# A change to a kernel

A Trainium2 kernel in raw Bass. Each change is traced through the code before it is run; then its result is given, and at the end why.

## The inputs

From the reference program:

~~~python
D_MODEL = 1024
BATCH = 1
SEQ = 256
DEPTH = 2
N_MIXERS = 2
MIX_WIDTH = D_MODEL
MEM_TOKENS = 256
MEM_HEADS = 4
MEM_WIDTH = MIX_WIDTH // 4
MEM_HEAD_DIM = MEM_WIDTH // MEM_HEADS
MAIN_WIDTH = MIX_WIDTH - MEM_WIDTH
ML_HEADS = 4
ML_HEAD_DIM = MAIN_WIDTH // ML_HEADS
ML_CHUNK = 64
CONV_WIDTH = 4
MLA_HEADS = 6
MLA_NOPE = 128
MLA_ROPE = 64
MLA_QK = MLA_NOPE + MLA_ROPE
MLA_V = MAIN_WIDTH // MLA_HEADS
Q_LORA = 384
KV_LORA = 128
ROPE_THETA = 10000.0
Q_BLOCK = 128
D_FF = 3584
N_EXPERTS = 8
TOP_K = 2
EPS = 1e-6
ML_IN = 4 * MAIN_WIDTH + 2 * ML_HEADS + MEM_WIDTH
MLA_IN = Q_LORA + KV_LORA + MLA_ROPE + MEM_WIDTH
kernel_name = "hybrid_mlstm_mla_memory_moe"
_drawn_inputs = setup_inputs
def setup_inputs(seed: int = 0) -> dict:
    key = jax.random.key(seed)
    ks = iter(jax.random.split(key, 48))
    f32 = jnp.float32
    nrm = lambda shape, fan_in: jax.random.normal(next(ks), shape, f32) * fan_in ** -0.5
    gain = lambda n: 1.0 + 0.02 * jax.random.normal(next(ks), (n,), f32)
    x = jax.random.normal(next(ks), (BATCH, SEQ, D_MODEL), f32)
    mem = jax.random.normal(next(ks), (BATCH, MEM_TOKENS, D_MODEL), f32)
    offset = jax.random.randint(next(ks), (BATCH, 1), 0, 1024, dtype=jnp.int32)
    positions = offset + jnp.arange(SEQ, dtype=jnp.int32)[None, :]
    return {
        "x": x, "mem": mem, "positions": positions,
        "mem_norm": gain(D_MODEL), "w_mem_kv": nrm((D_MODEL, 2 * MEM_WIDTH), D_MODEL),
        "ln_mix0": gain(D_MODEL), "w_in0": nrm((D_MODEL, ML_IN), D_MODEL),
        "conv_w0": nrm((CONV_WIDTH, 2 * MAIN_WIDTH), CONV_WIDTH),
        "b_i0": 0.1 * jax.random.normal(next(ks), (ML_HEADS,), f32),
        "b_f0": 3.0 + 0.1 * jax.random.normal(next(ks), (ML_HEADS,), f32),
        "h_norm0": gain(ML_HEAD_DIM), "mq_norm0": gain(MEM_HEAD_DIM), "mk_norm0": gain(MEM_HEAD_DIM),
        "w_out0": nrm((MIX_WIDTH, D_MODEL), MIX_WIDTH),
        "ln_ffn0": gain(D_MODEL), "w_gate0": nrm((D_MODEL, D_FF), D_MODEL),
        "w_up0": nrm((D_MODEL, D_FF), D_MODEL), "w_down0": nrm((D_FF, D_MODEL), D_FF),
        "ln_mix1": gain(D_MODEL), "w_in1": nrm((D_MODEL, MLA_IN), D_MODEL),
        "cq_norm1": gain(Q_LORA), "ckv_norm1": gain(KV_LORA),
        "w_uq1": nrm((Q_LORA, MLA_HEADS * MLA_QK), Q_LORA),
        "w_ukv1": nrm((KV_LORA, MLA_HEADS * (MLA_NOPE + MLA_V)), KV_LORA),
        "q_norm1": gain(MLA_QK), "k_norm1": gain(MLA_QK),
        "mq_norm1": gain(MEM_HEAD_DIM), "mk_norm1": gain(MEM_HEAD_DIM),
        "w_out1": nrm((MIX_WIDTH, D_MODEL), MIX_WIDTH),
        "ln_ffn1": gain(D_MODEL), "w_router1": nrm((D_MODEL, N_EXPERTS), D_MODEL),
        "we_gate1": nrm((N_EXPERTS, D_MODEL, D_FF), D_MODEL),
        "we_up1": nrm((N_EXPERTS, D_MODEL, D_FF), D_MODEL),
        "we_down1": nrm((N_EXPERTS, D_FF, D_MODEL), D_FF),
    }
def setup_inputs(seed=0):
    import zlib
    import numpy as np
    out = dict(_drawn_inputs(seed))
    spreads = {}
    factors = {'mem_norm': 3.296,
     'b_i0': 64.0,
     'mq_norm0': 8.0,
     'mk_norm0': 4.388,
     'ln_mix1': 3.004,
     'cq_norm1': 4.691,
     'ckv_norm1': 3.122,
     'q_norm1': 2.763,
     'k_norm1': 4.873,
     'mq_norm1': 8.0,
     'mk_norm1': 8.0,
     'ln_ffn1': 4.959}
    for name, (base, spread) in spreads.items():
        noise = np.random.default_rng([zlib.crc32(name.encode()), seed]).standard_normal(out[name].shape)
        drawn = base * np.exp(spread * noise) if base else spread * noise
        out[name] = __import__('jax').numpy.asarray(drawn.astype(out[name].dtype))
    for name, factor in factors.items():
        out[name] = (out[name] * factor).astype(out[name].dtype)
    return out
~~~

## The kernel

This version passes the check below. Parts that the changes do not touch are left out, as marked.

~~~python
from contextlib import ExitStack
import concourse.bass as bass
from concourse import mybir
F32 = mybir.dt.float32
F32R = mybir.dt.float32r
I32 = mybir.dt.int32
ALU = mybir.AluOpType
ACT = mybir.ActivationFunctionType
AX = mybir.AxisListType.X
P = 128
EPS = 1e-6
ROPE_THETA = 10000.0
# ... lines 13 to 32 left out
):
    _, S, D = x.shape
    TB = S // P
    KD = D // P
    MH = 4
# ... lines 38 to 54 left out
    FC = 512
# ... lines 56 to 62 left out
    HALF_SLOTS = P // 2
# ... lines 64 to 67 left out
    with ExitStack() as ctx:
        sem_of = {}
        def sem(name):
            if name not in sem_of:
                sem_of[name] = ctx.enter_context(nc.semaphore(name))
            return sem_of[name]
        def sb(name, shape, dt=F32, scope=ctx):
            return scope.enter_context(nc.sbuf_tensor(name, shape, dt))
        B = [ctx.enter_context(nc.psum_tensor(f"bank{i}", [P, 512], F32)) for i in range(8)]
# ... lines 77 to 80 left out
        xT_hi = sb("xT_hi", [P, KD, S], F32R)
        xT_lo = sb("xT_lo", [P, KD, S], F32R)
        xr = sb("xr", [P, TB, D])
# ... lines 84 to 86 left out
        before = sb("before", [P, P])
# ... lines 88 to 91 left out
        gains = sb("gains", [P, P])
# ... lines 93 to 100 left out
        kmT = sb("kmT", [P, 2, S])
# ... lines 102 to 104 left out
        rows, at = {}, 0
# ... lines 106 to 110 left out
        G = {name: a for name, (a, _) in rows.items()}
        y = xr
        qmT = sb("qmT", [P, 2, S])
# ... lines 114 to 151 left out
        with part:
# ... lines 153 to 158 left out
            xg = sb("xg", [P, D], scope=part)
# ... lines 160 to 183 left out
        x_rows = nc.dram_tensor("x_rows", [S + P, D], F32, kind="Internal").ap()
# ... lines 185 to 187 left out
        flat3 = lambda t: t.rearrange("p a b -> p (a b)")
        pT = flat(qS[:, :, :, :]).rearrange("p (h c) -> p h c", h=AH)
        mem_rows = (flat3(decay[:, :, :])[:, 0:D], late[:, :])
        kmTs_0, kmTs_1 = km[:, :, :], c1[:, 0, :].rearrange("p (a s) -> p a s", a=2)
        pm = lambda t, hd: flat3(xr[:, :, :])[:, (t * MH + hd) * S:(t * MH + hd + 1) * S]
        by_block = lambda ap: ap.rearrange("p (t s) -> p t s", t=TB)
        pmT_0 = lambda hd: by_block(flat3(og[:, :, :])[:, hd * 512:(hd + 1) * 512] if hd < 3 else late[:, 0:512])
        pmT_1 = lambda hd: xr[:, :, hd * S:(hd + 1) * S]
# ... lines 196 to 215 left out
        first, chunks = chunks, chunks_b
# ... lines 217 to 228 left out
        sizes = {i: s for i, (s, _) in enumerate(first)} | {C_IN1 + i: s for i, (s, _) in enumerate(chunks)}
        straight = {i: v for i, (_, v) in enumerate(first)} | {C_IN1 + i: v for i, (_, v) in enumerate(chunks)}
# ... lines 231 to 245 left out
        back_bank = lambda half, t: B[(6, 0)[half] + t]
        scattered_before = lambda u: 32 + 16 * u + 16 * sum(v < u for v in NARROW_UNITS)
        xT = (xT_hi, xT_lo)
        wS = (w_hi, w_lo)
# ... lines 250 to 255 stand in the diff
        F = lambda ap: ap.bitcast(F32)
        raw_here = [sem(f"raw_here{i}") for i in range(RAW_SLOTS)]
        hi_ready, lo_ready, piece_used = sem("hi_ready"), sem("lo_ready"), sem("piece_used")
        EARLY = ("mem", "mix0")
        N_EARLY = 2 * KD
        N_ROW_DMAS = len(rows) - len(EARLY) + 2 + 4 + 1
        TILE_OUT0, TILE_IN1, TILE_OUT1 = 5, 7, 15
# ... lines 263 to 265 left out
        Q0, MQ0, K0, L0 = 0, H12, H12 + TB * MH, 2 * H12 + TB * MH
# ... lines 267 to 270 left out
        q_squares = [None, (last_pair[:, 0:384], last_pair[:, 384:768]),
                     (c1[:, 1, 0:384], flat3(c2[:, :, :])[:, 0:384])]
# ... lines 273 to 277 left out
        def copied(t):
            return t + 1 if t <= TILE_OUT0 else t
# ... lines 280 to 283 left out
        def _(sp):
# ... lines 285 to 294 left out
            def small_rows():
                n_dma = 0
                sp.wait_ge(sem("pool_step"), 1)
                for name, (a, vec) in rows.items():
# ... lines 299 to 317 left out
                sp.dma_start(hnorm_bc[:, :], h_norm0.partition_broadcast(P)).then_inc(sem("bias_here"), 16)
# ... lines 319 to 338 left out
            for c, src in straight.items():
                if c < C_FFN:
                    if c != C_MEM:
                        fetch(c, sizes[c], src)
                    if c == RAW_SLOTS - 1:
                        small_rows()
                        sp.dma_start(qrope_bc[:, :], q_norm1[NOPE:QKD].partition_broadcast(P)).then_inc(
                            sem("tables_here"), 16)
                        sp.dma_start(krope_bc[:, :], k_norm1[NOPE:QKD].partition_broadcast(P)).then_inc(
# ... lines 348 to 352 left out
            def cols(w):
# ... lines 354 to 408 left out
            for n, (half, t) in enumerate(QUARTERS):
                sp.wait_ge(sem("h_added"), n + 1)
                cols = slice(half * 512, (half + 1) * 512)
                sp.dma_start(out_v[:, t, cols], h[:, t, cols]).then_inc(sem("stored"), 16)
            sp.wait_ge(sem("stored"), 16 * len(QUARTERS))
        @block.gpsimd
        def _(pool):
# ... lines 416 to 454 left out
            def turn_halves(src, dst, t1, t2, c, s):
# ... lines 456 to 459 left out
                step(pool.tensor_tensor(dst[:, :, 0:HALF], t1, t2, ALU.subtract))
# ... lines 461 to 467 left out
            pool.wait_ge(sem("tile_evacuated"), copied(TILE_IN1 + 1))
            pool.tensor_tensor(kr[:, 0], k_r, k_r, ALU.mult).then_inc(sem("kr_squared"), 1)
            step(pool.tensor_tensor(kr[:, 1], k_r, krope_bc[:, :].unsqueeze(1).to_broadcast([P, TB, ROPE]), ALU.mult))
            pool.wait_ge(sem("pool_step"), n)
# ... lines 472 to 480 stand in the diff
                pool.dma_start(rows[S:S + P, :], y_out[:, :]).then_inc(sem("scattered"), 16)
            pool.wait_ge(sem("x_rows_here"), 16)
            pool.wait_ge(sem("h_rows_here"), 16)
            pool.wait_ge(sem("scattered"), 32)
            pool.wait_ge(sem("slots_known"), 1)
            pool.tensor_copy(rows_now[:, :], rows_next[:, :]).then_inc(sem("slots_kept"), 1)
            for u in range(NE - 1):
                pool.wait_ge(sem("slots_known"), u + 2)
                pool.wait_ge(sem("gather_psum"), 2 * u + 2)
                pool.indirect_dma_start(xg[:, :], None, x_rows,
# ... lines 491 to 493 left out
                parts = (slice(0, HALF_SLOTS), slice(HALF_SLOTS, P)) if u in NARROW_UNITS else (slice(0, P),)
# ... lines 495 to 502 left out
            pool.dma_start(h[:, :, :], tokens(h_rows)).then_inc(sem("h_back"), 16)
        @block.tensor
        def _(pe):
            def mm(o, a, b, start, stop, **kw):
                return pe.matmul(o, a, b, start=start, stop=stop, skip_group_check=True, **kw)
            def transpose_rows(src, nk, bank0=0, normed=None, after=None):
                for t in range(TB):
# ... lines 510 to 513 left out
                    for k in range(0, nk, 2):
                        for kk in (k, k + 1):
                            last = pe.transpose(B[bank0 + k // 2][:, (kk - k) * S + t * P:(kk - k) * S + (t + 1) * P],
                                                src(t, kk), ident[:, :])
# ... lines 518 to 523 left out
            def columns(parts, n, bank, ready=None, between=None, rows_first=False, turn_order=(1, 2, 3, 4), inside=None,
                        late=None, behind_first=None):
                seen, total = 0, sum(len(ks) for _, _, ks in parts)
                def product(w, i, k, tb, first, stop):
                    for a, b in TERMS:
                        last = mm(bank[tb][:, 0:n], xT[a][:, k, tb * P:(tb + 1) * P], w[b][:, i, :],
                                  start=(first and (a, b) == (0, 0)), stop=(stop and (a, b) == TERMS[-1]))
# ... lines 531 to 562 left out
            def proj(parts, n, ready=None, between=None, rows_first=False, turn_order=(1, 2, 3, 4), inside=None, late=None, behind_first=None):
                t = tiles[0]
                tiles[0] += 1
                if t >= 2:
                    pe.wait_ge(sem("tile_evacuated"), copied(t - 2))
                columns(parts, n, [tile_bank(t, tb) for tb in range(TB)], ready, between, rows_first, turn_order,
                        inside, late, behind_first=behind_first)
            def ukv(i):
                t, c = tiles[0], C_UKV + i
                tiles[0] += 1
                if i < 2:
                    pe.wait_ge(sem("tile_evacuated"), copied(t - 2))
# ... lines 575 to 582 left out
            def uq(i):
                t = tiles[0]
                tiles[0] += 1
                pe.wait_ge(sem("tile_evacuated"), copied(t - (2 if i == 2 else 3)))
# ... lines 587 to 615 left out
            def gates_turned():
                pe.wait_ge(sem("tile_evacuated"), 1)
# ... lines 618 to 672 left out
            def mem_scores(layer, kmTs, heads=range(MH)):
                pe.wait_ge(sem("qk_copied"), 4)
                pe.wait_ge(sem("mem_ops_ready"), layer + 1)
                for hd in heads:
# ... lines 677 to 680 left out
                    last.then_inc(sem("mem_scores"), 1)
            def mem_turned(layer):
                for hd in range(MH):
                    pe.wait_ge(sem("mem_probs"), MH * layer + hd + 1)
# ... lines 685 to 689 left out
            def mem_sums(layer, pmT, bank, heads=range(MH)):
                for hd in heads:
                    pe.wait_ge(sem("mem_pT"), MH * layer + hd + 1)
# ... lines 693 to 704 left out
            def head_scores():
                pe.wait_ge(sem("mem_added"), 1)
                def score(hd, sbk, r, b, whole):
                    cols = slice(0, S) if sbk == 0 else slice(S, S + P)
# ... lines 709 to 723 left out
            def head_sums():
                pe.wait_ge(sem("tile_evacuated"), 3)
                for hd in range(LH):
# ... lines 727 to 730 left out
                    mm(bank[:, S:S + LD + 1], decay[:, hd, S:S + P], vA[:, 1, hd, 0:LD + 1], False, True).then_inc(
# ... lines 732 to 755 left out
            def block_turned(t):
                pe.wait_ge(sem("rows_added"), t + 1)
# ... lines 758 to 849 left out
            def c1_turned():
                pe.wait_ge(sem("tile_evacuated"), copied(TILE_IN1))
# ... lines 852 to 856 left out
            pe.wait_ge(sem("tile_evacuated"), copied(TILE_IN1 + 1))
# ... lines 858 to 877 left out
            pe.wait_ge(sem("tile_evacuated"), copied(TILE_UQ + 1))
# ... lines 879 to 884 left out
            pe.wait_ge(sem("tile_evacuated"), copied(TILE_UQ + 2))
# ... lines 886 to 914 left out
            def values(hd):
# ... lines 916 to 918 left out
                mm(bank[:, c + P:c + S], vS[:, 0, hd, :], pT[:, hd, P:S], True, False)
                last = mm(bank[:, c + P:c + S], vS[:, 1, hd, :], pT[:, hd, S:S + P], False, True)
                if hd % 2:
                    last.then_inc(sem("xT_psum"), 1)
            def mem_rows_turned():
                for kk in range(2):
                    for t in range(TB):
                        last = pe.transpose(B[1][:, kk * S + t * P:kk * S + (t + 1) * P],
                                            y[:, t, MAIN + kk * P:MAIN + (kk + 1) * P], ident[:, :])
# ... lines 928 to 932 left out
            for hd in range(MH):
                pe.wait_ge(sem("mem_pT"), MH + hd + 1)
# ... lines 935 to 961 left out
            for t in range(TB):
                pe.wait_ge(sem("rows_added"), 2 * TB + t + 1)
# ... lines 964 to 967 left out
            for t in range(TB):
                pe.wait_ge(sem("router_first"), t + 1)
                pe.wait_ge(sem("router_second"), t + 1)
                for k in range(KD):
                    last = mm(B[4 + t][:, 0:KD * NE], hT[t][:, k * P:(k + 1) * P], wr_wide[:, k * NE:(k + KD) * NE], k == 0, k == KD - 1)
                last.then_inc(sem("logits_psum"), 1)
            keep_busy(8, 6)
            pe.wait_ge(sem("routed"), TB)
            mask = rt[:, 5]
            mm(B[5][:, 0:NE], before[:, :], mask[:, 0, :], True, True)
            mm(B[5][:, NE:2 * NE], ones[:, :], mask[:, 0, :], True, False)
# ... lines 979 to 989 stand in the diff
            def turn(u):
                pe.wait_ge(sem("cur_ready"), u + 1)
                for t in range(TB):
                    last = mm(B[3][:, S:S + 3], F(onehot[:, t, :]), cur[:, 2:5, t], t == 0, t == TB - 1)
# ... lines 994 to 999 left out
            def turn_rows():
                for t in range(TB):
                    last = pe.transpose(B[3][:, t * P:(t + 1) * P], F(onehot[:, t, :]), ident[:, :])
                last.then_inc(sem("rows_turned"), 1)
            def gathered_turned(u):
                pe.wait_ge(sem("rows_gathered"), 16 * u)
                for k in range(KD):
                    last = pe.transpose(B[k // 4][:, (k % 4) * P:(k % 4 + 1) * P], xg[:, k * P:(k + 1) * P], ident[:, :])
                    if k % 4 == 3:
                        last.then_inc(sem("gather_psum"), 1)
            def e_in(c, which, more):
                for j in range(4):
                    pe.wait_ge(lo_ready, 2 * c + j + 1 + 2 * more)
                    w = [split_piece(x, c + j // 2, UP, j % 2) for x in wS]
                    for i in range(2):
                        k = 2 * j + i
                        for a, b in TERMS:
                            last = mm(B[which][:, :], xT[a][:, k, 0:P], w[b][:, i, :],
                                      start=(k == 0 and (a, b) == (0, 0)), stop=(k == KD - 1 and (a, b) == TERMS[-1]))
                    last.then_inc(piece_used, 1)
            def e_in_wide(c, banks, more, gathered=None, inside=None):
                for k in range(KD):
                    if gathered is not None and k % 4 == 0:
                        pe.wait_ge(sem("gather_ready"), gathered + k // 4 + 1)
                    pe.wait_ge(lo_ready, 2 * c + k + 1 + 2 * more)
                    w = [split_piece(x, c + k // 2, WROW, k % 2) for x in wS]
                    for half in range(2):
                        for a, b in TERMS:
                            last = mm(B[banks[half]][:, :], xT[a][:, k, 0:P], w[b][:, 0, half * FC:(half + 1) * FC],
# ... lines 1029 to 1048 left out
            def e_down_end(c, more, u, by_columns, narrow):
                terms = down_terms(narrow)
                def product(j, half):
                    w = [split_piece(x, c + j // 2, DOWN, j % 2) for x in wS]
                    for a, b in terms:
                        last = mm(B[4 + half][:, :], eT[a][:, j, :], w[b][:, 0, half * 512:(half + 1) * 512],
# ... lines 1055 to 1076 left out
            def e_down(c, more, t, start, narrow, inside=None):
                terms = down_terms(narrow)
                for j in range(2 * FB):
# ... lines 1080 to 1085 left out
                    for half in range(2):
                        for a, b in terms:
                            last = mm(B[4 + half][:, :], eT[a][:, j, :], w[b][:, 0, half * 512:(half + 1) * 512],
                                      start=(start and j == 0 and (a, b) == (0, 0)), stop=False)
                    last.then_inc(piece_used, 1)
            def back(v):
                pe.wait_ge(sem("onehotT_ready"), v + 1)
                for half, t in QUARTERS:
                    if t == 0:
                        pe.wait_ge(sem("ys_ready"), 2 * v + half + 1)
                    for n, ys in enumerate((ys_hi, ys_lo)):
# ... lines 1097 to 1104 stand in the diff
                e_in_wide(C_MOE + 4, UP_BANKS, more)
                def e_step(i, start):
                    m = more + WIDE_STEP * i
                    n, t = n0 + 2 * i, t0 + 2 * i
# ... lines 1109 to 1131 left out
                e_down_end(c + 8, more, u, last, narrow)
                if last:
                    back(u - (NE - 1))
                    return
# ... lines 1136 to 1142 stand in the diff
            pe.wait_ge(sem("units_known"), 1)
            def extra_unit(j):
                n_over = pe.value_load(unit_i[0:1, NU_MAX:NU_MAX + 1], min_val=0, max_val=NU_MAX)
                with pe.If(n_over > j):
                    run_extra(j)
                    if j + 1 < EXTRA_BRANCHES:
                        extra_unit(j + 1)
# ... lines 1150 to 1156 stand in the diff
            extra_unit(0)
        @block.scalar
        def _(act):
            steps = [0]
# ... lines 1161 to 1166 left out
            def split_high(p, shape, more=0, lap=0):
# ... lines 1168 to 1174 left out
                act.activation(split_piece(w_hi, c, shape, half), raw_piece(c, shape, half), ACT.Copy).then_inc(hi_ready, 1)
# ... lines 1176 to 1179 left out
            def sumsq(rows_t, col, junk):
                return act.activation(junk, rows_t, ACT.Square, accum_out=stat[:, 0, col:col + 1])
            def norm_rows(halves_there):
                name, counts = halves_there
                for half in range(2):
                    for t in range(TB):
                        if half == 0:
                            act.wait_ge(sem(name), counts[t])
                        else:
                            rows_added[0] += 1
                            act.wait_ge(sem("rows_added"), rows_added[0])
                        r = slice(half * 512, (half + 1) * 512)
                        sumsq(h[:, t, r], 2 * t + half, xr[:, t, r]).then_inc(sem("sumsq_ready"), 1)
            rows_added = [0]
            def high_T(nk, base, gain, bank0=0, after=None, k0=0):
                for b in range(nk // 2):
# ... lines 1196 to 1198 left out
                    for kk in range(2):
                        k = 2 * b + kk
                        ins = act.activation(xT_hi[:, k0 + k, :], B[bank0 + b][:, kk * S:(kk + 1) * S], ACT.Copy,
                                             scale=1.0 if gain is None else gains[:, gain + k:gain + k + 1])
# ... lines 1203 to 1206 left out
            for name in EARLY:
                a, vec = rows[name]
# ... lines 1209 to 1212 left out
            def mem_sumsq(t):
                act.wait_ge(sem(f"mem_here{t}"), 16)
                sumsq(mem_rows[t], t, flat3(qkT[:, :, :])[:, t * D:(t + 1) * D]).then_inc(sem("sumsq_ready"), 1)
            mem_sumsq(0)
            act.wait_ge(sem("gains_psum"), 1)
            act.activation(gains[:, 0:N_EARLY], B[4][:, 0:N_EARLY], ACT.Copy).then_inc(sem("gains_ready"), 1)
# ... lines 1219 to 1222 left out
            for t in range(TB):
                act.wait_ge(sem(f"x_here{t}"), 16)
                sumsq(h[:, t, :], TB + t, xr[:, t, :]).then_inc(sem("sumsq_ready"), 1)
# ... lines 1226 to 1232 left out
            for t in range(TB):
                act.activation(vm[:, t, :], B[t][:, MEMW:2 * MEMW], ACT.Copy, scale=stat[:, 4, t:t + 1]).then_inc(
# ... lines 1235 to 1239 left out
            ins.then_inc(sem("tile_evacuated"), 1)
            def qk_out(t):
# ... lines 1242 to 1248 left out
                for q in range(QB):
                    b = QB * t + q
                    w = (TAPS - 1) * QKB + b
                    ins = act.activation(qkT[:, b, :], B[2 * (t % 2) + q // 2][:, (q % 2) * S:(q % 2 + 1) * S], ACT.Copy,
                                         scale=convw[:, w:w + 1])
# ... lines 1254 to 1256 left out
            act.activation(gains[:, N_EARLY:P], B[2][:, N_EARLY:P], ACT.Copy).then_inc(sem("gains_ready"), 1)
            act.activation(convw[:, :], B[3][:, 0:TAPS * QKB], ACT.Copy).then_inc(sem("gains_ready"), 1)
# ... lines 1259 to 1267 left out
            act.activation(gr[:, 5, :], gr[:, 5, :], ACT.Exp, scale=-1.0).then_inc(sem("gate_rows_ready"), 1)
            splits_to(2 * C_QK + 11)
            act.wait_ge(sem("kmT_psum"), 1)
            act.activation(kmT[:, :, :].rearrange("p a s -> p (a s)"), B[4][:, :], ACT.Copy).then_inc(sem("kmT_ready"), 1)
            qk_out(1)
            splits_to(2 * C_QK + 15)
            for hd in range(LH):
                act.wait_ge(sem("decay_exp"), hd + 1)
                act.activation(decay[:, hd, :], decay[:, hd, :], ACT.Exp, scale=-1.0).then_inc(sem("decay_ready"), 1)
# ... lines 1277 to 1289 left out
            def mem_turned(layer, pmT):
                for hd in range(MH):
                    act.wait_ge(sem("mem_pT_psum"), MH * layer + hd + 1)
                    act.activation(pmT(hd), by_block(B[hd][:, :]), ACT.Copy).then_inc(sem("mem_pT"), 1)
            def values_out(t):
# ... lines 1295 to 1298 left out
                ins.then_inc(sem("tile_evacuated"), 1)
            def gates_out(t):
                if t == 0:
                    whole(C_V + 6)
                for tb in range(TB):
# ... lines 1304 to 1308 left out
                    ins.then_inc(sem("tile_evacuated" if tb else "gate_first"), 1)
# ... lines 1310 to 1337 left out
            def half_sumsq(t, half):
                r = slice(half * 512, (half + 1) * 512)
                sumsq(h[:, t, r], 2 * t + half, xr[:, t, r]).then_inc(sem("sumsq_ready"), 1)
            act.wait_ge(sem("tile_evacuated"), copied(TILE_OUT0))
            for t in range(TB):
                half_sumsq(t, 0)
            for t in range(TB):
                act.wait_ge(sem("rows_added"), t + 1)
                half_sumsq(t, 1)
                for b in range(2):
                    act.wait_ge(sem("xT_psum"), 12 + 2 * t + b + 1)
                    for kk in range(4):
                        k = 4 * b + kk
                        ins = act.activation(xT_hi[:, k, t * P:(t + 1) * P], h_bank(t, k)[:, kk * P:(kk + 1) * P], ACT.Copy,
                                             scale=gains[:, G["ffn0"] + k:G["ffn0"] + k + 1])
# ... lines 1353 to 1356 left out
            def silu_gate(c, more, n):
# ... lines 1358 to 1360 left out
                for tb in range(TB):
                    ins = act.activation(silu_g[:, tb * FC:(tb + 1) * FC], B[tb][:, :], ACT.Silu,
                                         scale=stat[:, 4, 36 + tb:37 + tb])
# ... lines 1364 to 1390 left out
            for tb in range(TB):
                act.wait_ge(sem("aT_psum"), 2 * (NF - 1) + tb + 1)
                act.activation(xT_hi[:, 0:FB, tb * P:(tb + 1) * P], B[tb][:, :].rearrange("p (q s) -> p q s", q=FB),
                               ACT.Copy).then_inc(sem("aT_hi_last"), 1)
# ... lines 1395 to 1401 left out
            for tb in range(TB):
                ins = act.activation(c1[:, tb, :], tile_bank(TILE_IN1, tb)[:, :], ACT.Copy,
                                     scale=stat[:, 4, 36 + tb:37 + tb])
            ins.then_inc(sem("tile_evacuated"), 1)
            act.wait_ge(sem("tile_evacuated"), copied(TILE_IN1))
# ... lines 1407 to 1415 left out
            for tb in range(TB):
                ins = act.activation(c2[:, tb, :], tile_bank(TILE_IN1 + 1, tb)[:, 0:320], ACT.Copy,
                                     scale=stat[:, 4, 36 + tb:37 + tb])
            ins.then_inc(sem("tile_evacuated"), 1)
# ... lines 1420 to 1422 left out
            def ukv_out(i):
                whole(C_UKV + i + 1)
                for part_i, dst in ((0, kS), (1, vS)):
# ... lines 1426 to 1429 left out
                    ins.then_inc(sem("keys_copied" if part_i == 0 else "tile_evacuated"), 1)
            def uq_out(i):
                whole(C_UQ + i + 1)
                for tb in range(TB):
                    ins = act.activation(qS[:, tb, 2 * i:2 * i + 2, :].rearrange("p h d -> p (h d)"),
                                         three_banks(TILE_UQ + i, tb)[:, 0:384], ACT.Copy,
                                         scale=stat[:, 4, L0 + tb:L0 + 1 + tb])
                ins.then_inc(sem("tile_evacuated"), 1)
            def q_squared(i):
                act.wait_ge(sem("tile_evacuated"), copied(TILE_UQ + i))
# ... lines 1440 to 1448 left out
            def turned(dst, src, n, **kw):
                act.wait_ge(sem("headsT_psum"), n)
                act.activation(dst, src, ACT.Copy, **kw).then_inc(sem("headsT_ready"), 1)
            two = lambda ap: ap.rearrange("p h s -> p (h s)")
            ukv_out(0)
            act.wait_ge(sem("tile_evacuated"), copied(TILE_IN1 + 1))
# ... lines 1455 to 1459 left out
            act.activation(qmT[:, :, :].rearrange("p a s -> p (a s)"), B[2][:, :], ACT.Copy).then_inc(sem("qmT_copied"), 1)
# ... lines 1461 to 1467 left out
            turned(two(qT[:, 0:2, :]), B[3][:, :], 1, scale=small[:, 60:61])
            turned(two(qT[:, 2:4, :]), B[2][:, :], 2, scale=small[:, 60:61])
# ... lines 1470 to 1476 left out
            def last_pair_turned():
                turned(two(kT[:, 4:6, :]), B[2][:, :], 7)
                turned(two(qT[:, 4:6, :]), B[3][:, :], 8, scale=small[:, 60:61])
                turned(krT[:, 2, :], B[0][:, 0:S], 9)
                turned(qrT[:, 2, :], B[0][:, S:2 * S], 9)
            def probs_turned(hd):
                act.wait_ge(sem("pT_psum"), hd + 1)
                act.activation(pT[:, hd, :], B[PROB_BANK[hd]][:, 0:384], ACT.Copy).then_inc(sem("pT_ready"), 1)
            def probs_exp(hd):
                act.wait_ge(sem("score_bias"), hd + 1)
                for t in range(TB):
                    c = t * AH + hd
                    part_s = scr[:, hd, 0:P] if t == 0 else scr[:, hd, P:P + S]
                    ins = act.activation(part_s, part_s, ACT.Exp, bias=small[:, 12 + c:13 + c], scale=small[:, c:c + 1],
# ... lines 1491 to 1511 left out
            high_T(2, 24, None, bank0=3, k0=2)
            splits_to(2 * C_OUT1 + 2)
            splits_to(2 * C_OUT1 + 4)
            high_T(2, 25, None, bank0=0, k0=4)
# ... lines 1516 to 1539 stand in the diff
                    act.wait_ge(sem("eact_done"), n)
                for half in range(halves):
                    act.activation(silu_g[:, half * FC:(half + 1) * FC], B[GATE_BANKS[half]][:, :], ACT.Silu,
                                   scale=gslot[:, 1:2]).then_inc(sem("esilu_done"), 1)
            def high_part(q0, nq, bank, narrow):
                cols = slice(0, HALF_SLOTS if narrow else P)
                turned = bank[:, 0:nq * P].rearrange("p (q s) -> p q s", q=nq)
                return act.activation(eT[0][:, q0:q0 + nq, cols], turned[:, :, cols], ACT.Copy)
# ... lines 1548 to 1550 left out
            def keep_gate(u):
                act.wait_ge(sem("slots_known"), u + 1)
                act.activation(gslot[:, :], slot[:, 0:2], ACT.Copy).then_inc(sem("turned"), 1)
            def unit(u, narrow=False, last=False):
# ... lines 1555 to 1588 left out
                if last:
                    act.wait_ge(sem("rows_turned"), u - (NE - 1) + 1)
                    act.activation(onehotT[:, :], B[3][:, 0:S], ACT.Copy).then_inc(sem("onehotT_ready"), 1)
# ... lines 1592 to 1596 left out
                for half in range(2):
                    if last and half:
                        act.wait_ge(piece_used, 2 * (C_MOE + FFN_CHUNKS + more))
                    act.activation((ys_hi if last else y_out)[:, half * 512:(half + 1) * 512], B[4 + half][:, :], ACT.Copy,
                                   scale=gslot[:, 0:1]).then_inc(sem("ys_hi" if last else "y_scaled"), 1)
# ... lines 1602 to 1627 left out
        def _(dve):
# ... lines 1629 to 1638 left out
            def split_low(p, shape, more=0):
                c, half = p // 2, p % 2
                dve.wait_ge(hi_ready, p + 1 + 2 * more)
                dve.tensor_tensor(split_piece(w_lo, c, shape, half), raw_piece(c, shape, half),
                                  F(split_piece(w_hi, c, shape, half)), ALU.subtract).then_inc(lo_ready, 1)
# ... lines 1644 to 1661 left out
            def norm_rows():
                sums[0] += 2 * TB
                dve.wait_ge(sem("sumsq_ready"), sums[0])
# ... lines 1665 to 1667 left out
                for t in range(TB):
                    dve.tensor_scalar(xr[:, t, :], h[:, t, :], stat[:, 4, t:t + 1], None, ALU.mult).then_inc(
# ... lines 1670 to 1685 left out
            dve.wait_ge(sem("sumsq_ready"), 2 * TB)
            variance(2 * TB, D)
            rsqrt(2 * TB)
            for t in range(TB):
                dve.tensor_scalar(xr[:, t, :], h[:, t, :], stat[:, 4, TB + t:TB + t + 1], None, ALU.mult).then_inc(
# ... lines 1691 to 1715 left out
            dve.wait_ge(sem("tile_evacuated"), 1)
# ... lines 1717 to 1771 left out
            dve.tensor_scalar(kmTs_0, kmT[:, :, :], small[:, 40:41], float(MD) ** -0.5, ALU.mult, ALU.mult).then_inc(
# ... lines 1773 to 1777 left out
            def mem_max(layer):
                for hd in range(MH):
                    dve.wait_ge(sem("mem_scores"), MH * layer + hd + 1)
# ... lines 1781 to 1785 left out
            def mem_out(layer):
                dve.wait_ge(sem("mem_probs"), MH * (layer + 1))
# ... lines 1788 to 1833 left out
            def gated(half, t):
                if t:
                    dve.wait_ge(sem("tile_evacuated"), 4 + half)
                else:
                    dve.wait_ge(sem("gate_first"), half + 1)
                cols = slice(384 * half, 384 * half + 384)
# ... lines 1840 to 1876 left out
            def add_tile(t, c, half):
                for tb in range(TB):
# ... lines 1879 to 1885 left out
                    if half:
                        ins.then_inc(sem("rows_added"), 1)
                if not half:
                    ins.then_inc(sem("tile_evacuated"), 1)
            add_tile(TILE_OUT0, C_OUT0, 0)
            splits_to(2 * C_FFN + 3)
            def second_half_added(tb):
# ... lines 1893 to 1897 left out
                dve.tensor_tensor(h[:, tb, 512:1024], tile_bank(TILE_OUT0 + 1, tb)[:, :], h[:, tb, 512:1024],
                                  ALU.add).then_inc(sem("rows_added"), 1)
# ... lines 1900 to 1922 left out
            dve.wait_ge(sem("sumsq_ready"), sums[0])
# ... lines 1924 to 1962 left out
            for tb in range(TB):
                dve.wait_ge(sem("aT_hi_last"), tb + 1)
                dve.tensor_tensor(xT_lo[:, 0:FB, tb * P:(tb + 1) * P], B[tb][:, :].rearrange("p (q s) -> p q s", q=FB),
                                  F(xT_hi[:, 0:FB, tb * P:(tb + 1) * P]), ALU.subtract).then_inc(sem("aT_last"), 1)
            done[0] = 2 * C_IN1
            splits_to(2 * C_IN1 + 1)
            for t in range(TB):
                for half in range(2):
# ... lines 1971 to 1974 left out
                    dve.tensor_tensor(h[:, t, half * 512:(half + 1) * 512], B[4 + 2 * t + half][:, :],
                                      h[:, t, half * 512:(half + 1) * 512], ALU.add).then_inc(
                        sem("rows_added" if half else "half_added"), 1)
# ... lines 1978 to 1980 left out
            dve.wait_ge(sem("sumsq_ready"), sums[0])
# ... lines 1982 to 1997 left out
            dve.tensor_scalar(kmTs_1, kmT[:, :, :], small[:, 61:62], float(MD) ** -0.5, ALU.mult, ALU.mult).then_inc(
# ... lines 1999 to 2040 left out
            rsqrt(TB * MH + H12, MQ0)
# ... lines 2042 to 2051 left out
            dve.wait_ge(sem("tile_evacuated"), copied(TILE_UQ + 1))
            queries_rotated(slice(0, 4), [v[:, :, 0:4] for v in q2])
            chain(dve.tensor_copy(msmall[:, 0, :], stat[:, 4, MQ0:MQ0 + TB * MH]))
# ... lines 2055 to 2071 left out
            def probs_scaled(hd):
                dve.wait_ge(sem("probs_exp"), hd + 1)
                rs = slice(36 + hd, 36 + hd + AH + 1, AH)
# ... lines 2075 to 2080 left out
            queries_rotated(slice(4, 6), q2_last)
# ... lines 2082 to 2094 left out
            splits_to(2 * C_OUT1 + 1)
            low_T(2, 23, None, bank0=1, k0=6)
            low_T(2, 24, None, bank0=3, k0=2)
            splits_to(2 * C_OUT1 + 2)
# ... lines 2099 to 2111 stand in the diff
                own = lg[:, t, :].unsqueeze(2).to_broadcast([P, NE, NE])
                other = lg[:, t, :].unsqueeze(1).to_broadcast([P, NE, NE])
                above, equal = cmp[:, t, :, 0:NE], cmp[:, t, :, NE:2 * NE]
                step(dve.tensor_tensor(equal, other, own, ALU.is_equal))
# ... lines 2116 to 2135 left out
            dve.wait_ge(sem("sumsq_ready"), sums[0])
# ... lines 2137 to 2140 left out
            scale = stat[:, 4, 36:36 + TB]
            step(dve.tensor_copy(cur[:, 3, :], scale))
            step(dve.tensor_copy(cur[:, 4, :], row_no[:, 0:TB]))
            chain(dve.tensor_tensor(rt[:, 6], rt[:, 4], rt[:, 3], ALU.subtract))
            chain(dve.tensor_reduce(rt[:, 7, :, 1], rt[:, 6], AX, ALU.add))
            dve.tensor_tensor(rt[:, 7, :, 0], rt[:, 7, :, 1], scale, ALU.mult).then_inc(sem("top_diff"), 1)
# ... lines 2147 to 2198 left out
            def extra_units():
# ... lines 2200 to 2202 left out
                for t in range(TB):
                    step(dve.tensor_tensor(rt[:, 13, t, :], posc[:, t, :], rank[:, 0, :], ALU.subtract))
# ... lines 2205 to 2216 left out
                settle()
                chain(dve.tensor_tensor(extra[:, 0, :, 0, :], sel[:, :, :], per_unit(iota[:, 0:NE]), ALU.mult))
                chain(dve.tensor_reduce(unit_f[:, 0:NU_MAX], extra[0:1, 0, :, 0, :], AX, ALU.add))
                dve.tensor_copy(unit_i[:, :], unit_f[:, :]).then_inc(sem("units_known"), 1)
# ... lines 2221 to 2233 stand in the diff
                dve.wait_ge(sem("slot_copied"), u + 1)
                token = slot[:, 2:3]
                dve.tensor_scalar(no_token[:, :], token, 0.0, row_no[:, TB:TB + 1], ALU.is_equal, ALU.mult).then_inc(
                    sem("no_token_ready"), 1)
# ... lines 2238 to 2240 left out
            def scaled(u, v):
                dve.wait_ge(sem("turned"), u + 1)
                for half in range(2):
                    dve.wait_ge(sem("ys_hi"), 2 * v + half + 1)
                    dve.scalar_tensor_tensor(out=ys_lo[:, half * 512:(half + 1) * 512], in0=B[4 + half][:, :],
                                             scalar=gslot[:, 0:1], in1=F(ys_hi[:, half * 512:(half + 1) * 512]),
                                             op0=ALU.mult, op1=ALU.subtract).then_inc(sem("ys_ready"), 1)
# ... lines 2248 to 2253 left out
            def e_product(c, more, n, halves):
                dve.wait_ge(piece_used, 2 * (c + more))
                for half in range(halves):
                    cols = slice(half * FC, (half + 1) * FC)
                    dve.wait_ge(sem("esilu_done"), n + half + 1)
                    dve.scalar_tensor_tensor(out=act_f[:, cols], in0=B[UP_BANKS[half]][:, :], scalar=gslot[:, 1:2],
                                             in1=silu_g[:, cols], op0=ALU.mult, op1=ALU.mult).then_inc(
                        sem("eact_done"), 1)
            def low_part(q0, nq, bank, narrow):
                turned = bank[:, 0:nq * P].rearrange("p (q s) -> p q s", q=nq)
                q = slice(q0, q0 + nq)
                if narrow:
                    high, low = slice(0, HALF_SLOTS), slice(HALF_SLOTS, P)
                    return dve.tensor_tensor(eT[0][:, q, low], turned[:, :, low], F(eT[0][:, q, high]), ALU.subtract)
                return dve.tensor_tensor(eT[1][:, q, :], turned, F(eT[0][:, q, :]), ALU.subtract)
# ... lines 2269 to 2271 left out
            def unit(u, narrow=False, last=False):
                more, n0, t0 = FFN_CHUNKS * u, NF * u, (NF - 1) * u
                p0 = 2 * C_MOE
                first = u == 0
# ... lines 2276 to 2279 left out
                if first:
                    rank_experts()
                pieces(8, 10)
                if first:
                    order_units()
                pieces(10, 12)
                if first:
                    unit_products()
                pieces(12, 14)
                if first:
# ... lines 2290 to 2381 left out
~~~

## The check

Each version is built for the chip and then run in the instruction-level simulator with its race detector on. The run must end, and the outputs must be finite and agree with the reference within bounds. A version can fail by a data race, a semaphore race, a deadlock, NaN or inf, wrong values, a read of memory that it has not written, or a refusal by the build. The simulator fills memory that was never written with NaN and refuses most reads of bytes that still belong to an earlier tile. The race detector takes semaphore waits and drains, with what follows from them, as order. Queue order serves between TensorE's matmuls and transposes, except in the row-tile case below; on another engine it does not order a compute instruction's write after an earlier compute instruction's read, whatever the distance. It also counts as data races, when nothing orders them, two engines on one PSUM bank and 32-partition quadrant, reads included; two matmuls from different row tiles of one tiling mode into one bank and quadrant; and two Pool instructions in which different Q7 cores both read or both write the same 16 partitions, the cores being counted from each operand's start partition. A wait on an engine's compute instruction covers its earlier compute instructions. Most reads of SBUF or PSUM bytes last written under another tensor's name are refused, padding included.

## Change 1, to the kernel above

~~~diff
--- before.py
+++ after.py
@@ -250,6 +250,7 @@
         aT = (aT_hi, aT_lo)
         blocks = lambda t: t[:, :, :].rearrange("p q (r s) -> p (q r) s", r=2)
         eT = (blocks(aT_hi), blocks(aT_lo))
+        gain_bc = (flat3(kmT[:, :, :]), flat3(qmT[:, :, :]))
         GATE_BANKS, UP_BANKS = (0, 6), (1, 7)
         WIDE_STEP = 3 * WC // FC * 2
         SMALL = 8 + WIDE_STEP * (WIDE - 1)
@@ -472,9 +473,14 @@
             turn_halves(kr[:, 1], kr[:, 2], kr[:, 3, :, 0:HALF], kr[:, 3, :, HALF:], cos[:, :, :],
                         sin[:, :, :]).then_inc(sem("kr_turned"), 1)
             tokens = lambda rows: rows[0:S, :].rearrange("(b p) d -> p b d", p=P)
+            pool.wait_ge(sem("mem_scores"), 2 * MH)
+            for half in range(2):
+                pool.dma_start(gain_bc[half], ln_ffn1[half * 512:(half + 1) * 512].partition_broadcast(P)).then_inc(
+                    sem("gain_here"), 16)
             pool.wait_ge(sem("rows_added"), 3 * TB)
-            pool.dma_start(tokens(x_rows), h[:, :, :]).then_inc(sem("x_rows_here"), 16)
             pool.dma_start(tokens(h_rows), h[:, :, :]).then_inc(sem("h_rows_here"), 16)
+            pool.wait_ge(sem("rows_kept"), 2 * TB)
+            pool.dma_start(tokens(x_rows), xr[:, :, :]).then_inc(sem("x_rows_here"), 16)
             pool.memset(y_out[:, :], 0.0).then_inc(sem("y_cleared"), 1)
             pool.wait_ge(sem("y_cleared"), 1)
             for rows in (x_rows, h_rows):
@@ -979,11 +985,12 @@
             mm(B[5][:, NE:2 * NE], before[:, :], mask[:, 1, :], False, True)
             mm(B[5][:, 2 * NE:3 * NE], ones[:, :], mask[:, 0, :], True, False)
             mm(B[5][:, 2 * NE:3 * NE], ones[:, :], mask[:, 1, :], False, True).then_inc(sem("slots_psum"), 1)
-            def gather(u, rows):
+            def gather(u):
+                pe.wait_ge(sem("rows_kept"), 2 * TB)
                 pe.wait_ge(sem("onehot_ready"), u + 1)
                 for k in range(KD):
                     for t in range(TB):
-                        last = mm(B[k // 4][:, (k % 4) * P:(k % 4 + 1) * P], rows[:, t, k * P:(k + 1) * P],
+                        last = mm(B[k // 4][:, (k % 4) * P:(k % 4 + 1) * P], xr[:, t, k * P:(k + 1) * P],
                                   F(onehot[:, t, :]), t == 0, t == TB - 1)
                     if k % 4 == 3:
                         last.then_inc(sem("gather_psum"), 1)
@@ -1097,8 +1104,8 @@
                         last = mm(back_bank(half, t)[:, :], onehotT[:, t * P:(t + 1) * P],
                                   ys[:, half * 512:(half + 1) * 512], n == 0, n == 1)
                     last.then_inc(sem("back_psum"), 1)
-            def start_unit(u, first=False):
-                gather(u, h if first else xr)
+            def start_unit(u):
+                gather(u)
                 e_in_wide(C_MOE, GATE_BANKS, FFN_CHUNKS * u, gathered=2 * u, inside=lambda: turn(u))
             def unit(u, narrow=False, last=False):
                 more, n0, t0 = FFN_CHUNKS * u, NF * u, (NF - 1) * u
@@ -1136,7 +1143,7 @@
                 e_in_wide(C_MOE + FFN_CHUNKS, GATE_BANKS, more, gathered=2 * u + 2)
                 pe.wait_ge(sem("y_scaled"), 2 * u + 2)
             keep_busy(6, 6)
-            start_unit(0, first=True)
+            start_unit(0)
             for u in range(NE - 1):
                 unit(u, narrow=u in NARROW_UNITS)
             unit(NE - 1, narrow=NE - 1 in NARROW_UNITS, last=True)
@@ -1150,7 +1157,6 @@
                     else:
                         run_extra(NU_MAX - 1)
             def run_extra(j):
-                pe.wait_ge(sem("rows_kept"), TB)
                 pe.wait_ge(sem("h_added"), 4 * (j + 1))
                 start_unit(NE + j)
                 unit(NE + j, last=True)
@@ -1516,24 +1522,19 @@
             splits_to(2 * (C_MOE + 1) + 1)
             act.wait_ge(sem("tile_evacuated"), copied(TILE_OUT1))
             for t in range(TB):
-                sumsq(h[:, t, 0:512], 2 * t, xr[:, t, 0:512]).then_inc(sem("sumsq_ready"), 1)
+                sumsq(h[:, t, 0:512], 2 * t, xg[:, t * 512:(t + 1) * 512]).then_inc(sem("sumsq_ready"), 1)
             for t in range(TB):
                 act.wait_ge(sem("router_psum"), 2 * t + 1)
                 act.activation((act_f, silu_g)[t][:, 0:512], B[2 * t][:, :], ACT.Copy).then_inc(sem("router_first"), 1)
             for t in range(TB):
                 act.wait_ge(sem("rows_added"), 2 * TB + t + 1)
-                sumsq(h[:, t, 512:1024], 2 * t + 1, xr[:, t, 512:1024]).then_inc(sem("sumsq_ready"), 1)
-            act.wait_ge(sem("sumsq_ready"), 8 * TB)
-            for t in range(TB):
-                act.activation(xr[:, t, :], h[:, t, :], ACT.Copy).then_inc(sem("rows_kept"), 1)
+                act.wait_ge(sem("sumsq_ready"), 7 * TB)
+                sumsq(h[:, t, 512:1024], 2 * t + 1, xg[:, t * 512:(t + 1) * 512]).then_inc(sem("sumsq_ready"), 1)
             def gathered(u):
                 for b in range(2):
                     act.wait_ge(sem("gather_psum"), 2 * u + b + 1)
-                    for kk in range(4):
-                        k = 4 * b + kk
-                        ins = act.activation(xT_hi[:, k, 0:P], B[b][:, kk * P:(kk + 1) * P], ACT.Copy,
-                                             scale=gains[:, G["ffn1"] + k:G["ffn1"] + k + 1])
-                    ins.then_inc(sem("gather_hi"), 1)
+                    act.activation(xT_hi[:, 4 * b:4 * b + 4, 0:P], B[b][:, :].rearrange("p (k s) -> p k s", k=4),
+                                   ACT.Copy).then_inc(sem("gather_hi"), 1)
             def e_silu(c, more, n, halves):
                 act.wait_ge(piece_used, 2 * (c + more))
                 if n is not None:
@@ -2099,13 +2100,21 @@
             splits_to(2 * C_OUT1 + 3)
             splits_to(2 * C_OUT1 + 4)
             low_T(2, 25, None, bank0=0, k0=4)
+            def rows_kept(half):
+                cols = slice(half * 512, (half + 1) * 512)
+                for t in range(TB):
+                    dve.tensor_tensor(xr[:, t, cols], h[:, t, cols], gain_bc[half], ALU.mult).then_inc(
+                        sem("rows_kept"), 1)
             splits_to(2 * (C_OUT1 + 3) + 1)
             add_tile(TILE_OUT1, C_OUT1, 0)
             splits_to(2 * (C_MOE + 1) + 1)
+            dve.wait_ge(sem("gain_here"), 16 * 2)
+            rows_kept(0)
             add_tile(TILE_OUT1 + 1, C_OUT1 + 2, 1)
             for t in range(TB):
                 dve.wait_ge(sem("router_psum"), 2 * t + 2)
                 dve.tensor_copy((act_f, silu_g)[t][:, 512:1024], B[2 * t + 1][:, :]).then_inc(sem("router_second"), 1)
+            rows_kept(1)
             def route(t):
                 dve.wait_ge(sem("logits_psum"), t + 1)
                 chain(dve.tensor_copy(lg[:, t, :], B[4 + t][:, 0:NE]))
@@ -2221,13 +2230,9 @@
             def gathered(u):
                 for b in range(2):
                     dve.wait_ge(sem("gather_hi"), 2 * u + b + 1)
-                    for kk in range(4):
-                        k = 4 * b + kk
-                        ins = dve.scalar_tensor_tensor(
-                            out=xT_lo[:, k, 0:P], in0=B[b][:, kk * P:(kk + 1) * P],
-                            scalar=gains[:, G["ffn1"] + k:G["ffn1"] + k + 1], in1=F(xT_hi[:, k, 0:P]),
-                            op0=ALU.mult, op1=ALU.subtract)
-                    ins.then_inc(sem("gather_ready"), 1)
+                    k = slice(4 * b, 4 * b + 4)
+                    dve.tensor_tensor(xT_lo[:, k, 0:P], B[b][:, :].rearrange("p (k s) -> p k s", k=4),
+                                      F(xT_hi[:, k, 0:P]), ALU.subtract).then_inc(sem("gather_ready"), 1)
             def slots(u):
                 dve.wait_ge(sem("turn_psum"), u + 1)
                 dve.tensor_copy(slot[:, :], B[3][:, S:S + 3]).then_inc(sem("slot_copied"), 1)
~~~

### Trace

1. The diff, hunk by hunk.
- `gain_bc` views `kmT` and `qmT` as two [P, 512] halves.
- Pool waits `mem_scores` 8 and issues two broadcast DMAs on `gain_here`. It stores `h` to `h_rows`, then `xr` to `x_rows` after `rows_kept` 4.
- PE `gather` reads only `xr` and waits `rows_kept` 4; `start_unit` loses `first`, and `run_extra` loses a wait on `rows_kept` 2.
- ACT moves its `sumsq` junk to `xg`, drops the `xr` copies, and makes `gathered` one copy per bank without gain.
- DVE adds `rows_kept(0)` and `rows_kept(1)`, which multiply `h` by the gain into `xr`; its `gathered` becomes one subtract per bank.

2. Shapes. `kmT` is [P, 2, 256], so `flat3` gives 512 fp32, as does `qmT`. Each DMA writes 512 broadcast columns of `ln_ffn1`, fp32 to fp32. `h[:, t, cols]`, `gain_bc[half]` and `xr[:, t, cols]` are all [128, 512]. `B[b]` viewed as (k s) with k=4 is [128, 4, 128], matching `xT_hi[:, 4b:4b+4, 0:128]`. VectorE takes one PSUM input and one SBUF input there. These operands are legal.

3. Are `kmT` and `qmT` free when Pool overwrites them? `kmTs_1` is made from `kmT` by DVE. PE `mem_scores` waits `mem_ops_ready` at layer+1 and `qk_copied`, then reads `kmTs` and `qmT`. Value 2*MH = 8 is the last layer-1 score. The Pool wait therefore follows the printed PE readers and, through their waits, the production of `kmTs_1`. No later printed line reads either buffer; the body of `keep_busy` is left out.

4. Could the Pool move make a cycle? DVE waits `gain_here` 32 before `rows_kept(0)`. Pool reaches those DMAs after the kr work and layer-1 scores, neither of which needs the new rows. Pool then waits `rows_added` 6, raised by `add_tile(TILE_OUT1 + 1, ..., 1)`, and `rows_kept` 4, raised by two calls of two trips. PE logits need `router_first` and `router_second`, both issued before anything needs `rows_kept`. There is no cycle. Both gain DMAs share a semaphore, but only the full 32 is waited for, so both have landed.

5. `xr` before `rows_kept(0)`: `y` and `pmT_1` live there. The first out1 tile is computed by PE after its transposes of `y`, and `add_tile(TILE_OUT1, C_OUT1, 0)` must consume that tile. PE completes in order. DVE's new writes are thus behind the earlier PE reads of `xr`, and ACT's junk no longer goes to `xr`.

6. ACT junk and counts. The old final count was 8*TB = 16 with four increments here, so the count before this section is 12. The two first-half calls bring 14 = 7*TB. Trip t=0 of the second loop waits 14 and rewrites `xg[:, 0:512]`; trip t=1 still has at least 14 and rewrites the other half. The rewrites are ordered by ACT waiting on its own completions, even with two `router_first` activations between. The first Pool write of `xg` in the loop follows `gather_psum` and `slots_known`, downstream of the sums. The allocation around `xg` is left out.

7. `rows_kept(1)`: does DVE read `h[:, t, 512:1024]` after its own adds with an order? `add_tile(..., 1)` increments `rows_added`. PE waits `2*TB + t + 1` before the second-half turns, and DVE waits `router_psum` 2 and then 4 before its copies. At 4, both additions are covered through PE. This half closes by that round trip.

8. `rows_kept(0)`: does the same hold for `h[:, t, 0:512]`? The adds are DVE instructions in `add_tile(TILE_OUT1, C_OUT1, 0)`, with `ins.then_inc(sem("tile_evacuated"), 1)` on the last. Next comes `splits_to(2 * (C_MOE + 1) + 1)`, then `dve.wait_ge(sem("gain_here"), 16 * 2)`, then the tensor_tensor reading h at t=0 and t=1. No DVE wait on `tile_evacuated` stands between. The reader that the old code had here was ACT, behind `act.wait_ge(sem("tile_evacuated"), copied(TILE_OUT1))`.

9. Could another wait carry the order? `gain_here` comes from Pool, whose gate is `mem_scores` 8, earlier than out1. `split_low` waits `hi_ready`; ACT issues those splits before its `tile_evacuated` wait for TILE_OUT1, so their hi increments do not follow the addition that way. Slot reuse through `piece_used` or a refetched raw slot could bring a dependence on a lo split after the addition, but only if it comes around within the few pieces up to C_MOE+1; those waits and slot counts are left out. No printed line closes the path.

10. Does queue order suffice? The Trainium skill says, under the DRAIN heading, that the pipeline flush does not make a same-engine read after write safe, and that a semaphore or an intervening DVE op removes the stale data measured. The splits are intervening ops, so the values may well be right. The detector, however, takes waits and drains as order, and this pair has neither in print. The kernel's habit of waiting on its own counters (`slot_copied`, `y_cleared`, `sumsq_ready` 14) points the same way.

11. Values. `x_rows` now holds gained rows, the padding rows are zeroed, and `gather` and the extras both read gained `xr`. The gain is therefore applied once, and the row scale stays in `gslot[:, 1:2]`. The removed extra wait is contained in `gather`'s stronger one. `y_out` is still zeroed before `scattered` 32.

12. Forecast. Buffers, counts and arithmetic hold. The one access left open is DVE's read of the first half of `h` in `rows_kept(0)`, after DVE's own addition, with no printed ordering wait. A data race there is the likeliest first failure, with doubt because of the intervening splits and the unprinted reuse waits.

Verdict before the run: it fails with a data race (chance of passing: 46 in 100).

### Result

The version failed with a data race.

~~~text
RaceCondition: Single-core race (core 0)
READ(h) without proper synchronization with prior op WRITE(h) which is DVE instruction #550, but this READ is only synchronized with DVE instructions through #547.
Prior Instruction I-17821 : DVE TensorTensor wait:S[piece_used]>=156 out=[dt.float32@h_set:[[2048, 128], [1, 512]]] in=[dt.float32@bank6_set:[[512, 128], [1, 512]], dt.float32@h_set:[[2048, 128], [1, 512]]] op=AluOpType.add 
Current Instruction I-17833 : DVE TensorTensor wait:S[gain_here]>=32 out=[dt.float32@xr_set:[[2048, 128], [1, 512]]] in=[dt.float32@h_set:[[2048, 128], [1, 512]], dt.float32@kmT_set:[[512, 128], [1, 512]]] op=AluOpType.mult  update:S[rows_kept]++1
~~~

## Trying a fix

Step 8 of the trace found this: DVE #550 (I-17821) is the `h` addition of `add_tile(TILE_OUT1, C_OUT1, 0)`, reading bank6. I-17833, the `rows_kept(0)` multiply, waits only `gain_here` 32, while DVE is synchronized with itself through #547. The missing order is `tile_evacuated` at `copied(TILE_OUT1)`, 15.

~~~diff
--- before.py
+++ after.py
@@ -2109,4 +2109,5 @@
             add_tile(TILE_OUT1, C_OUT1, 0)
             splits_to(2 * (C_MOE + 1) + 1)
+            dve.wait_ge(sem("tile_evacuated"), copied(TILE_OUT1))
             dve.wait_ge(sem("gain_here"), 16 * 2)
             rows_kept(0)
~~~

The increment sits on the last of the two first-half additions, so count 15 covers both before either multiply. ACT already waits for the same count, and DVE has issued the increment earlier, so no cycle or uncounted increment should arise. The second half is ordered by `rows_added` and `router_psum`. What remains is a hidden race on `xr`, `xg` or the reused `kmT` and `qmT`, whose earlier uses are partly left out. Chance of passing: 84 in 100.

The patched version passed the check.

The run confirms that one wait on `tile_evacuated` 15 lets the whole change pass the check; the patched version was not run on a chip. The wait cures the fault: it puts DVE's two first-half additions before the `rows_kept(0)` multiplies that read their output. The forecast's order for the second half rested partly on left-out lines; the pass bears it out. No other printed place needs mending.

## Why change 1 failed

The deciding rule is the stated check's: semaphore waits and drains, with what follows from them, make order, while queue position on DVE does not. Before the change no DVE multiply read `h` here. On ACT, `sumsq` and later the copy of `h` into `xr` read the first half, both behind `act.wait_ge(sem("tile_evacuated"), copied(TILE_OUT1))`; that wait stayed on ACT when DVE took over the making of `xr`.

On a chip: not run. The Trainium skill's Vector engine page says DRAIN does not make a same-engine read after write safe, but that one intervening DVE op removed the stale data it measured. The second first-half addition lies between the reported write and its read, however many splits follow in left-out lines, so harm is unlikely, though not tested.

The trace in hindsight. The trace's forecast of a data race was right. Steps 8 and 10 decided it and hold: step 8 found the read without its wait, and step 10 applied the rule on DVE queue order. Step 9's doubt about reuse waits through `piece_used` is settled: whatever they bring does not reach the addition.

Step 7 rested on left-out lines, since the increments of `router_psum` are not printed. The patched version adds no wait before `rows_kept(1)` and passes, so the round trip through PE is enough for the check. Steps 3 and 6 also left `keep_busy` and the allocation around `xg` open; the patched version keeps those accesses and passes the check. Step 6's counts hold: 16 - 4 = 12, then 14 = 7 * TB.

To carry over. When a new VectorE read takes over data that another engine used to read behind a semaphore, check that a wait or a drain, directly or through another engine as in the second half here, orders it after VectorE's own earlier write, because neither queue order nor a wait on an unrelated DMA provides that order.
